# A change to a kernel

A Trainium2 kernel in raw Bass. Each change is traced through the code before it is run; then its result is given, and at the end why.

## The inputs

From the reference program:

~~~python
D_MODEL = 1024
BATCH = 1
SEQ = 128
DEPTH = 2
DEC_BATCH = 1
DEC_SEQ = 256
PAST_LEN = 128
GRID_W = 64
EPS = 1e-6
ROPE_BASE = 10000.0
N_EVEN = (DEPTH + 1) // 2
N_ODD = DEPTH // 2
DA_HEADS = 4
DA_DIM = 64
DA_WIDTH = DA_HEADS * 2 * DA_DIM
Q_BLOCK = 128
GLA_HEADS = 4
GLA_DK = 64
GLA_DV = 128
GLA_WIDTH = GLA_HEADS * GLA_DV
GLA_GATE_RANK = 16
GLA_TAU = 16.0
GLA_CHUNK = 64
MIX_WIDTH = DA_WIDTH + GLA_WIDTH
IN0_WIDTHS = (2 * DA_HEADS * DA_DIM, 2 * DA_HEADS * DA_DIM, DA_HEADS * 2 * DA_DIM,
              GLA_HEADS * GLA_DK, GLA_HEADS * GLA_DK, GLA_HEADS * GLA_DV, GLA_HEADS * GLA_DV,
              2 * GLA_GATE_RANK)
IN0_WIDTH = sum(IN0_WIDTHS)
S5_GROUP_CH = 16
S5_GROUPS = D_MODEL // S5_GROUP_CH
S5_P = 64
PEER_HEADS = 8
PEER_NKEYS = 128
PEER_N = PEER_NKEYS * PEER_NKEYS
PEER_QDIM = 256
PEER_TOPK = 16
PEER_TOKEN_BLOCK = 128
kernel_name = "hybrid_diffusion_prefix_step"
F32 = jnp.float32
~~~

The reference program's inputs, by name, type and shape:

~~~text
x_prompt: float32 [1, 128, 1024]
x_sample: float32 [1, 256, 1024]
cache_da_k: float32 [1, 1, 128, 8, 64]
cache_da_v: float32 [1, 1, 128, 4, 128]
state_gla: float32 [1, 1, 2, 4, 64, 128]
state_s5: float32 [1, 1, 2, 64, 64, 2]
c: float32 [1, 1024]
c_ctx: float32 [1024]
ada_w: float32 [2, 1024, 6144]
ada_b: float32 [2, 6144]
norm_g: float32 [2, 2, 1024]
final_norm_g: float32 [1024]
mix0_w_in: float32 [1, 1024, 3104]
mix0_w_out: float32 [1, 1024, 1024]
da_lam: float32 [1, 4, 64]
da_subln_g: float32 [1, 128]
gla_gate_up: float32 [1, 2, 16, 256]
gla_gate_bias: float32 [1, 2, 256]
gla_norm_g: float32 [1, 128]
s5_w_in: float32 [1, 1024, 1024]
s5_a_re: float32 [1, 2, 64, 64]
s5_a_im: float32 [1, 2, 64, 64]
s5_log_dt: float32 [1, 2, 64]
s5_b_re: float32 [1, 2, 64, 64, 16]
s5_b_im: float32 [1, 2, 64, 64, 16]
s5_c_re: float32 [1, 2, 64, 16, 64]
s5_c_im: float32 [1, 2, 64, 16, 64]
s5_d: float32 [1, 1024]
s5_w_out: float32 [1, 1024, 2048]
peer_w_query: float32 [2, 1024, 2048]
peer_sub_keys: float32 [2, 8, 2, 128, 128]
peer_u: float32 [2, 16384, 1024]
peer_v: float32 [2, 16384, 1024]
~~~

## The kernel

This version passes the check below. Parts that the changes do not touch are left out, as marked.

~~~python
import math
from contextlib import ExitStack
import numpy as np
import concourse.bass as bass
from concourse import mybir
from concourse.alu_op_type import AluOpType as ALU
ACT = mybir.ActivationFunctionType
F32 = mybir.dt.float32
F32R = mybir.dt.float32r
F16 = mybir.dt.float16
I32 = mybir.dt.int32
U32 = mybir.dt.uint32
X_AXIS = mybir.AxisListType.X
P = 128
D = 1024
KC = D // P
# ... lines 17 to 29 left out
MODS = 6 * KC
EARLY_MODS = 2 * KC
IN_ROWS, OUT_ROWS = 2 * KC + 2, KC - 2
LATE_MODS = 2 * MODS - EARLY_MODS - IN_ROWS - OUT_ROWS
CAND_LEN = [TOPK // (a + 1) for a in range(TOPK)]
# ... lines 35 to 74 left out
    def sb(self, name, shape, dt=F32):
        return self.mem.enter_context(self.nc.sbuf_tensor(f"{self.name}_{name}", shape, dt))
    def ps(self, name, shape):
        return self.mem.enter_context(self.nc.psum_tensor(f"{self.name}_{name}", shape, F32))
    def sem(self, name):
        return self.sems.new(f"{self.name}_{name}")
# ... lines 81 to 91 left out
    def __init__(self, eng, sem, base=0):
        self.eng, self.sem, self.base, self.n = eng, sem, base, 0
# ... lines 94 to 105 left out
def modulation(nc, sems, cx, d, sp5, y, first):
    NW = 3
    N = EARLY_MODS // 4
    with Stage(nc, sems, "mod") as s:
# ... lines 110 to 120 left out
        with nc.Block() as block:
# ... lines 122 to 164 left out
            def _(act):
# ... lines 166 to 169 left out
                for i in range(N):
# ... lines 171 to 173 left out
                    nc.scalar.activation(row[0:2, i % NW], acc[0:2, i % NW, :], ACT.Copy).then_inc(copied, 1)
# ... lines 175 to 230 left out
class First:
# ... lines 232 to 236 left out
    def load(self, sp, i):
        sp.dma_start(self.raw[i], self.tiles[i]).then_inc(self.loaded[i], 16)
    def high_part(self, act, i):
        act.wait_ge(self.loaded[i], 16)
        self.nc.scalar.activation(r32(self.hi[:, i]), self.raw[i], ACT.Copy).then_inc(self.high, 1)
# ... lines 242 to 263 left out
class S5Chain:
# ... lines 265 to 280 left out
    def curves(self, act):
# ... lines 282 to 288 left out
        nc.scalar.activation(self.tab.mag8.rearrange("p q d -> p (q d)"), self.t2[:], ACT.Exp, scale=float(CH)).then_inc(self.curved, 1)
# ... lines 290 to 311 left out
    def angles(self, dve):
# ... lines 313 to 318 left out
        dve.sem_inc(self.asked, 1)
# ... lines 320 to 327 left out
        dve.sem_inc(self.asked, 1)
# ... lines 329 to 353 left out
        both = lambda a: (a[:, 0], a[:, 1])
# ... lines 355 to 363 left out
        both = lambda a: (a[:, 0], a[:, 1])
# ... lines 365 to 390 left out
        both = lambda a: (a[:, 0], a[:, 1])
# ... lines 392 to 400 left out
    def inner(self, dve, dr):
# ... lines 402 to 406 left out
        dst = tuple(self.tab.wt[:, :, ri, dr * QUAD:(dr + 1) * QUAD, :] for ri in range(3))
# ... lines 408 to 412 left out
        dst = tuple(self.tab.vt[:, :, ri, dr * QUAD:(dr + 1) * QUAD, :] for ri in range(2))
# ... lines 414 to 416 left out
def norm(nc, sems, cx, name, hi, lo, layer=0, which=0, m=None, gate=None, final=None):
    with Stage(nc, sems, name) as s:
# ... lines 419 to 421 left out
        with nc.Block() as block:
# ... lines 423 to 436 left out
            def _(dve):
                st = Steps(dve, own)
                if m is None:
                    dve.sem_inc(ready, KC)
# ... lines 441 to 472 left out
class Norm:
    def __init__(self, nc, s, cx, hi, lo, layer, which, sq, h, root, rstd):
        self.nc, self.cx, self.hi, self.lo, self.layer, self.which = nc, cx, hi, lo, layer, which
# ... lines 476 to 486 left out
    def shifts(self, act, ss):
        nc, cx = self.nc, self.cx
        act.wait_ge(self.summed, 1)
        nc.scalar.activation(self.root, ss, ACT.Sqrt, bias=cx.eps[:, 0:1], scale=1.0 / D).then_inc(self.rooted, 1)
        for k in range(KC):
# ... lines 492 to 498 left out
            nc.scalar.activation(r32(self.hi[:, k]), self.h[:, k], ACT.Copy).then_inc(self.high, 1)
    def pieces(self, act):
        for k in range(KC):
            act.wait_ge(self.shifted, k + 1)
            self.nc.scalar.activation(r32(self.hi[:, k]), self.h[:, k], ACT.Copy).then_inc(self.high, 1)
    def lows(self, dve):
        nc, cx = self.nc, self.cx
# ... lines 506 to 515 left out
        nc, cx = self.nc, self.cx
# ... lines 517 to 525 left out
class Rows:
    AHEAD = 2
    def __init__(self, nc, s, cx, d, first, n, at, silu, ring, used):
        self.nc, self.cx, self.d, self.first, self.n, self.at = nc, cx, d, first, n, at
# ... lines 530 to 532 left out
    def begin(self, sp, kept=True):
        sp.dma_start(self.silu, self.d["silu" if kept else "cond_rows"]).then_inc(self.filled, 16)
    def load(self, sp, i):
        if i >= self.AHEAD:
            sp.wait_ge(self.used, i - self.AHEAD + 1)
        sp.dma_start(self.ring[:, i % self.AHEAD], self.d["ada_rows"][self.first + i]).then_inc(self.loaded[i % self.AHEAD], 16)
# ... lines 539 to 549 left out
def mix_input(nc, sems, cx, d, w_dram, hi, lo, y, v, tab, chain, first):
# ... lines 551 to 553 left out
    with Stage(nc, sems, "in0") as s:
# ... lines 555 to 568 left out
        rows = Rows(nc, s, cx, d, 0, IN_ROWS, EARLY_MODS, silu[:], ring[:], spare[:])
        def raw(i):
            return first.raw[i] if i < First.N else w[:, i % NW]
        with nc.Block() as block:
# ... lines 573 to 598 left out
            def _(pe):
                def product(i):
# ... lines 601 to 628 left out
            def _(act):
                def high_part(i):
# ... lines 631 to 636 left out
                    nc.scalar.activation(r32(wh[u]), raw(i), ACT.Copy).then_inc(high, 1)
                def place(m):
                    act.wait_ge(turned, m + 1)
                    nc.scalar.activation(v[:, :, m // 4, (m % 4) * P:(m % 4 + 1) * P], tr[:, m % 2, 0:T].rearrange("p (t c) -> p t c", t=NT), ACT.Copy).then_inc(placed, 1)
# ... lines 641 to 643 left out
                for i in range(N):
# ... lines 645 to 653 left out
                    nc.scalar.activation(out, acc[:, i % NW, 0:T], ACT.Copy).then_inc(copied, 1)
                    if i + NW < N:
                        high_part(i + NW)
                    if i == 4:
                        act.wait_ge(rows.filled, 16)
# ... lines 659 to 664 left out
            def _(dve):
# ... lines 666 to 672 left out
                for i in range(First.SPLIT, N):
# ... lines 674 to 685 left out
                    if i == 9:
                        chain.inner(dve, 1)
                        dve.sem_inc(chain.made, 1)
# ... lines 689 to 692 left out
class Ahead:
# ... lines 694 to 702 left out
    def load(self, sp, d, b):
        src = d["w_query"][self.layer, b:b + 1]
        sp.dma_start(self.ur[:, b], src.rearrange("a p k m -> p (a k) m")).then_inc(self.loaded[b], 16)
    def high_part(self, act, b):
        act.wait_ge(self.loaded[b], 16)
        self.nc.scalar.activation(r32(self.uh[:, b]), self.ur[:, b], ACT.Copy).then_inc(self.high, 1)
# ... lines 709 to 722 left out
def mix_output(nc, sems, cx, d, hi, lo, first, ahead):
    NW, N = 4, KC
    with Stage(nc, sems, "out0") as s:
# ... lines 726 to 735 left out
        rows = Rows(nc, s, cx, d, IN_ROWS, OUT_ROWS, EARLY_MODS + IN_ROWS, silu[:], ring[:], spare[:])
        def raw(i):
            return first.raw[i] if i < First.N else w[:, i % NW]
        with nc.Block() as block:
            @block.sync
            def _(sp):
                def load(i):
                    if i >= NW + First.N:
                        sp.wait_ge(split, i - NW - First.SPLIT + 1)
                    sp.dma_start(w[:, i % NW], d["w_out0"][i]).then_inc(loaded[i % NW], 16)
# ... lines 746 to 761 left out
            def _(dve):
# ... lines 763 to 792 left out
                dve.wait_ge(rows.used, OUT_ROWS)
# ... lines 794 to 816 left out
            def _(act):
                def high_part(i):
# ... lines 819 to 825 left out
                    nc.scalar.activation(r32(wh[u]), raw(i), ACT.Copy).then_inc(high, 1)
# ... lines 827 to 838 left out
def scan_output(nc, sems, cx, d, scanned, hi, lo, fin, ahead):
    NW, N = 4, 2 * KC
    with Stage(nc, sems, "out1") as s:
# ... lines 842 to 847 left out
        with nc.Block() as block:
# ... lines 849 to 912 left out
            def _(act):
                def high_part(i):
# ... lines 915 to 918 left out
                    nc.scalar.activation(r32(wh[:, u]), w[:, u], ACT.Copy).then_inc(high, 1)
# ... lines 920 to 960 left out
def attention(nc, sems, cx, d, y, v, o, cache):
# ... lines 962 to 965 left out
    with Stage(nc, sems, "att") as s:
# ... lines 967 to 978 left out
        with nc.Block() as block:
# ... lines 980 to 1067 left out
            def _(act):
# ... lines 1069 to 1071 left out
                nc.scalar.activation(kn[:].rearrange("p h k -> p (h k)"), tr[:, 0, :], ACT.Copy).then_inc(kcopied, 1)
# ... lines 1073 to 1080 left out
                def head_out(i):
                    h = items[i][0]
                    act.wait_ge(attended, i + 1)
                    nc.scalar.activation(o[:, h, :], ob[:, h % 2, 0:T], ACT.Copy).then_inc(ocopied, 1)
                exps(0)
                for i, (h, q) in enumerate(items):
# ... lines 1087 to 1091 left out
                    nc.scalar.activation(at[:, i % 2, 0:nk[i]], tr[:, i % 2, 0:nk[i]], ACT.Copy).then_inc(tcopied, 1)
# ... lines 1093 to 1095 left out
class Caches:
# ... lines 1097 to 1100 left out
        self.ga, self.gg = s.sb("ga", [P, 1]), s.sb("gg", [P, 1])
        self.attention, self.gla = s.sem("att_loaded"), s.sem("gla_loaded")
    def load(self, sp, d):
        sp.dma_start(self.lp[:], d["da_lam"]).then_inc(self.attention, 16)
        sp.dma_start(self.ck[:], d["cache_k"]).then_inc(self.attention, 16)
        sp.dma_start(self.cv[:], d["cache_v"]).then_inc(self.attention, 16)
        sp.dma_start(self.gu[:], d["gate_up"]).then_inc(self.gla, 16)
        sp.dma_start(self.gb[:], d["gate_bias"]).then_inc(self.gla, 16)
        sp.dma_start(self.s0[:], d["state_gla"]).then_inc(self.gla, 16)
        sp.dma_start(self.ga[:], d["subln_g"]).then_inc(self.gla, 16)
        sp.dma_start(self.gg[:], d["gla_g"]).then_inc(self.gla, 16)
def gla(nc, sems, cx, d, y, v, oa, o, hi, lo, cache, first):
# ... lines 1113 to 1116 left out
    with Stage(nc, sems, "gla") as s:
# ... lines 1118 to 1122 left out
        S = s.sb("S", [P, X, NCH, P])
# ... lines 1124 to 1128 left out
        ga, gg = s.sb("ga", [P, 1]), s.sb("gg", [P, 1])
# ... lines 1130 to 1135 left out
        scored, masked, outed, ocopied, stored = (s.sem(x) for x in ("scored", "masked", "o_done", "o_copied", "stored"))
# ... lines 1137 to 1142 left out
        rows = lambda hh: slice(64 * hh, 64 * hh + 64)
        with nc.Block() as block:
# ... lines 1145 to 1152 left out
            def _(pe):
# ... lines 1154 to 1183 left out
                def scores(i):
                    hp, t = pairs[i]
                    cols = slice(t * P, (t + 1) * P)
                    if i >= 2:
                        pe.wait_ge(masked, i - 1)
# ... lines 1189 to 1193 left out
                def outputs(i):
                    hp, t = pairs[i]
                    pe.wait_ge(masked, i + 1)
                    if hp and t == 0:
                        pe.wait_ge(ocopied, 2)
                    for hh in range(2):
                        h = 2 * hp + hh
                        pe.matmul(ob[:, hh, t * P:(t + 1) * P], v[:, t, 1, h * P:(h + 1) * P], ams[:, i % 2, hh], start=True, stop=False,
                                  skip_group_check=True)
                    for c in (2 * t, 2 * t + 1):
                        for dr in range(2):
                            x = 2 * dr + hp
                            for hh in range(2):
                                mm = pe.matmul(ob[:, hh, c * CHUNK:(c + 1) * CHUNK], S[rows(hh), x, c, :], qd[rows(hh), x, c * CHUNK:(c + 1) * CHUNK],
                                               start=False, stop=dr == 1, skip_group_check=True)
                    mm.then_inc(outed, 1)
# ... lines 1210 to 1243 left out
            def _(dve):
# ... lines 1245 to 1280 left out
                dve.sem_inc(cums, 1)
# ... lines 1282 to 1297 left out
                for i, (x, chunks, q, j) in enumerate(steps):
# ... lines 1299 to 1303 left out
                    dst = (sf, unread)[q][:, x, :] if last else S[:, x, chunks[q][j + 1], :]
                    vec.scalar_tensor_tensor(dst, S[:, x, c, :], el[:, x, c:c + 1], wk[:, i % 4, 0:P], ALU.mult, ALU.add).then_inc(folded, 1)
                def mask(i):
# ... lines 1307 to 1313 left out
                    vec.tensor_tensor(ams[:, i % 2], am[:, i % 2, 0], am[:, i % 2, 1], ALU.add).then_inc(masked, 1)
# ... lines 1315 to 1366 left out
            def _(act):
# ... lines 1368 to 1373 left out
                def pair_out(hp):
                    act.wait_ge(outed, NT * (hp + 1))
                    for hh in range(2):
                        nc.scalar.activation(o[:, 2 * hp + hh], ob[:, hh, 0:T], ACT.Copy).then_inc(ocopied, 1)
                    act.wait_ge(ocopied, 2 * hp + 2)
                    nc.scalar.activation(sqg[:, 2 * hp:2 * hp + 2], o[:, 2 * hp:2 * hp + 2], ACT.Square).then_inc(squared, 1)
                def high_part(k, x):
                    act.wait_ge(normed, k + 1)
                    nc.scalar.activation(r32(hi[:, k]), x, ACT.Copy).then_inc(high, 1)
# ... lines 1383 to 1396 left out
                for x in range(X):
                    act.wait_ge(turned, x + 1)
                    nc.scalar.activation(ken[:, x].rearrange("p t k -> p (t k)"), wk[:, x, 0:T], ACT.Copy).then_inc(tcopied, 1)
# ... lines 1400 to 1436 left out
def slots(eng, emit, looped=True):
# ... lines 1438 to 1467 left out
class Builds:
# ... lines 1469 to 1481 left out
    def load(self, sp, q):
        b, n = q % 2, QP * CH
        if q >= 2:
            sp.wait_ge(self.built, 4 * self.OPS * (q - 1))
        sp.dma_start(self.bc[:, b], self.d["s5_bc"][q]).then_inc(self.loaded[b], 16)
        sp.dma_start(self.tab[:, b, 0:3 * n], self.d["s5_tab"][:, q * 3 * n:(q + 1) * 3 * n]).then_inc(self.loaded[b], 16)
        sp.dma_start(self.tab[:, b, 3 * n:5 * n], self.d["s5_tab"][:, 3 * KC * n + q * 2 * n:3 * KC * n + (q + 1) * 2 * n]).then_inc(self.loaded[b], 16)
    def transfers(self, sp, n):
# ... lines 1490 to 1492 left out
        for u in range(self.UNITS):
            if n == self.slot_of(self.OPS * (u + 1) - 1) + 1:
                sp.wait_ge(self.built, self.OPS * (u + 1))
                sp.dma_start(self.d["s5_wv"][u], self.out[:, u % 2]).then_inc(self.stored, 16)
# ... lines 1497 to 1500 left out
    def operation(self, dve, i):
        v, (u, o) = self.nc.vector, divmod(i, self.OPS)
        q, kind, dr = u // 4, u // 2 % 2, u % 2
# ... lines 1504 to 1508 left out
        tables = lambda k: self.tab[:, b, (3 * kind + k) * n:(3 * kind + k + 1) * n].rearrange("p (g s) -> p g s", g=QP)[:, half].unsqueeze(3).to_broadcast(shape)
# ... lines 1510 to 1516 left out
        if o == 1:
            if u:
                dve.wait_ge(self.built, self.OPS * u)
            ins = v.tensor_tensor(part, chans(1), tables(1 if kind else 2), ALU.mult)
# ... lines 1521 to 1528 left out
        if o == 5:
            dve.wait_ge(self.built, self.OPS * u + 5)
            ins = v.tensor_tensor(im, im, part, ALU.subtract if kind else ALU.add)
# ... lines 1532 to 1539 left out
def mix_experts(nc, s, cx, d, layer, hi, lo, acc, ahead):
# ... lines 1541 to 1574 left out
    bank = s.ps("s", [P, 2, 512])
# ... lines 1576 to 1579 left out
    uload, vload, gload = ([s.sem(f"{k}{b}_loaded") for b in range(2)] for k in "uvg")
# ... lines 1581 to 1587 left out
        s.sem(x) for x in ("gates_applied", "v_high", "v_low", "w_high", "w_low", "valued"))
    gates_dram = d["gates"]
    with nc.Block() as block:
        @block.sync
        def _(sp):
            def table(block, b):
                src = d["peer_u"][layer, bass.ds(block, 1)]
                sp.dma_start(ur[:, b], src.rearrange("a p (k m) -> p (a k) m", k=KC)).then_inc(uload[b], 16)
            def value(n, b):
                src = d["peer_v"][layer, bass.ds(n, 1)]
                sp.dma_start(vr[:, b], src.rearrange("a p m -> p (a m)")).then_inc(vload[b], 16)
            def gate(n, b):
                src = gates_dram[:, :, bass.ds(n, 1), :]
                sp.dma_start(gr[:, b], src.rearrange("h p a c -> p h (a c)")).then_inc(gload[b], 16)
            sp.dma_start(keys[:], d["sub_keys"][layer]).then_inc(keys_loaded, 16)
            for b in range(2):
                sp.sem_inc(uload[b], 16)
            with sp.Fori(1, J // 2) as i:
                for b in range(2):
                    sp.wait_ge(ulow, i * 4 + 2 * b + 2)
                    src = d["w_query"][layer, bass.ds(i * 2 + b, 1)]
                    sp.dma_start(ur[:, b], src.rearrange("a p k m -> p (a k) m")).then_inc(uload[b], 16)
            sp.wait_ge(nm.ready, KC)
            sp.dma_start(d["x_kept"], cx.x[:]).then_inc(xkept, 16)
            with sp.Fori(0, (LOW + 2) // 2) as i:
# ... lines 1613 to 1655 left out
        def _(pe):
            def product(m, b, low, base, whole=False, first=False):
# ... lines 1658 to 1672 left out
            def early(m, b):
                product(m, b, ulow, m * 2 + 5)
# ... lines 1675 to 1681 left out
            def late(n):
                product(n + J, n % 2, ulow2, n - LOW + 1, whole=True)
# ... lines 1684 to 1692 left out
            pe.sem_inc(scored, 2)
            pe.sem_inc(valued, 2)
# ... lines 1695 to 1698 left out
            for j in range(J):
                product(j, j % 2, ulow, j * 2 + 5, first=j == 0)
# ... lines 1701 to 1703 left out
            with pe.Fori(0, LOW // 2) as i:
# ... lines 1705 to 1709 left out
            for k in range(3):
                for t in range(NT):
                    mm = pe.transpose(acc[:, 2 + k, t * P:(t + 1) * P], pick[:, k, t * P:(t + 1) * P], cx.ident)
# ... lines 1713 to 1721 left out
            def slot(z):
# ... lines 1723 to 1725 left out
                for t in range(NT):
                    w = slice(t * P, (t + 1) * P)
# ... lines 1728 to 1732 left out
                if z.has(RING):
                    product(z.n + (J + RING), b, ulow2, z.n + (RING - LOW + 1), whole=True)
            slots(pe, slot)
        @block.scalar
        def _(act):
            copy = ACT.Copy
# ... lines 1739 to 1757 left out
            def early(n):
                if n:
                    gelu(n + J - 1, 1 - n % 2, bass.ds(n - 1, 1))
                high(n + J + 1, 1 - n % 2, (n + J + 1) // 2, uhigh if n + 1 < LOW else uhigh2)
            def gates(c):
# ... lines 1763 to 1770 left out
                src = acc[:, 2 * (c % 3):2 * (c % 3) + 2, :].rearrange("p b (t k) -> p (b t) k", k=P)
                nc.scalar.activation(out, src, copy, scale=1.0 / GATE_SCALE).then_inc(evacd, 1)
                if at + CT == HALF:
                    act.wait_ge(evacd, c + 1)
                    dst = gates_dram[part]
                    if half == 0:
                        act.dma_start(dst, stg[:, 0]).then_inc(gst0, 16)
                    else:
                        act.dma_start(dst[:, 0:SOON], stg[:, 1, 0:SOON]).then_inc(gst1, 16)
# ... lines 1780 to 1783 left out
            act.sem_inc(drained, 2)
            act.sem_inc(uhigh, 4)
# ... lines 1786 to 1802 left out
            for k, dst in ((0, i1d), (1, i2d)):
                nc.scalar.activation(dst[:], acc[:, 2 + k, 0:T].unsqueeze(2).to_broadcast([P, T, 2]), copy).then_inc(taken, 1)
# ... lines 1805 to 1810 left out
            def value_high(z, ahead):
                b = (z.first + ahead) % 2
                act.wait_ge(vload[b], z.turn(ahead) * 16 + 16)
# ... lines 1814 to 1843 left out
        def _(pool):
            pool.sem_inc(ulow, 4 + 4)
            with pool.Fori(1, (J + LOW) // 2) as i:
# ... lines 1847 to 1851 left out
        def _(dve):
# ... lines 1853 to 1860 left out
            def find(j, half):
                for t in range(NT):
                    row = sc[:, j, t] if half == 0 else sc2[:, j % 2, t]
                    at = t * PH + j // 2, j % 2, slice(8 * half, 8 * half + 8)
                    st.done(v.max_index(ix[(slice(None),) + at], v16[(slice(None),) + at], row))
# ... lines 1866 to 1889 left out
            while a < TOPK:
                n = CAND_LEN[a]
                rows = CAND_LEN.count(n) if n <= 2 else 1
                out = cand[:, :, CAND_START[a]:CAND_START[a] + n * rows].rearrange("p h (r b) -> p h r b", r=rows)
                st.done(v.tensor_tensor(out, s1[:, :, a:a + rows].unsqueeze(3).to_broadcast([P, TH, rows, n]),
                                        s2[:, :, 0:n].unsqueeze(2).to_broadcast([P, TH, rows, n]), ALU.add))
                a += rows
# ... lines 1897 to 2014 left out
            dve.sem_inc(vlow, 2)
# ... lines 2016 to 2067 left out
def add_experts(nc, sems, cx, name, layer, acc):
    with Stage(nc, sems, name) as s:
# ... lines 2070 to 2072 left out
        with nc.Block() as block:
            @block.scalar
            def _(act):
                for n in range(2 * NT):
                    nc.scalar.activation(out[:, n // 2, (n % 2) * 512:(n % 2 + 1) * 512], acc[:, n, :], ACT.Copy).then_inc(copied, 1)
            @block.tensor
            def _(pe):
                for n in range(2 * NT):
# ... lines 2081 to 2083 left out
                    for j in range(4):
                        mm = pe.transpose(tr[:, n % 2, j * P:(j + 1) * P], out[:, n // 2, (4 * (n % 2) + j) * P:(4 * (n % 2) + j + 1) * P], cx.ident)
# ... lines 2086 to 2096 left out
CH = 8
GC = P // CH
MID = 4
NPAIR = 32
NPD = 2 * NPAIR
QUAD = 4
QP = 2 * QUAD
CP, CS = TP // CH, (T - TP) // CH
SLOTS = CP + CS + 2
SEQS = ((0, CP), (CP + 1, CS))
ROWS = SLOTS - 1
MIN_LOG = -10.0
def s5_input(nc, sems, cx, d, u, y, par):
    NW = 2
    with Stage(nc, sems, "in1") as s:
# ... lines 2112 to 2114 left out
        E = s.sb("E", [P, 2, NPD, CS])
        uq, U = s.sb("uq", [P, 2, CH, CP + CS]), s.sb("U", [CP + CS, 2, QP, CH, GC])
# ... lines 2117 to 2119 left out
        masked, split, summed, copied = (s.sem(x) for x in ("masked", "split", "summed", "copied"))
# ... lines 2121 to 2123 left out
        quads = lambda a: a.rearrange("p (q d j) n -> p q d j n", d=2, j=QUAD)
        def post_parts(dr, at, n):
            m = min(n + 1, CS)
            return (slice(at, at + m), slice(0, m), 1) if dr == 0 else (slice(at + n + 1 - m, at + n + 1), slice(0, m), -1)
        def pre_parts(dr, at, n):
            return (slice(at + 1, at + n + 1), slice(0, n), 1) if dr == 0 else (slice(at, at + n), slice(0, n), -1)
        with nc.Block() as block:
# ... lines 2131 to 2143 left out
            def _(pe):
                def product(i):
# ... lines 2146 to 2156 left out
                def turn(q):
# ... lines 2158 to 2160 left out
                    for st_ in range(CH):
                        mm = pe.matmul(pa[0:CP + CS, st_ // 4, (st_ % 4) * P:(st_ % 4 + 1) * P], uq[:, q % 2, st_], cx.ident, start=True, stop=True)
                    mm.then_inc(ut, 1)
                def chunk(q):
# ... lines 2165 to 2167 left out
                    for g in range(QP):
                        lhs = U[:, q % 2, g].rearrange("k s c -> k (s c)")
                        mm = pe.matmul(pb[:, q % 2, g * (CP + CS):(g + 1) * (CP + CS)], lhs, cx.ident[0:CP + CS, 0:CP + CS], start=True, stop=True)
                    mm.then_inc(ub, 1)
                nm.sums(pe, ss[:])
                for i in range(KC + 2):
                    if i < KC:
                        product(i)
# ... lines 2176 to 2180 left out
            def _(act):
                def group(q):
# ... lines 2183 to 2185 left out
                    for h_ in range(2):
                        src = pa[0:CP + CS, h_, :].rearrange("k (s g c) -> k s g c", s=CH // 2, g=QP)
                        ins = nc.scalar.activation(U[:, q % 2, :, h_ * CH // 2:(h_ + 1) * CH // 2, :].rearrange("k g s c -> k s g c"), src, ACT.Copy)
                    ins.then_inc(uu, 1)
                def place(q):
                    act.wait_ge(ub, q + 1)
                    src = pb[:, q % 2, 0:QP * (CP + CS)].rearrange("p (g k) -> p g k", g=QP)
                    dst = par.uc[:, q * QP:(q + 1) * QP, :]
                    nc.scalar.activation(dst[:, :, 1:CP + 1], src[:, :, 0:CP], ACT.Copy)
                    nc.scalar.activation(dst[:, :, CP + 2:SLOTS], src[:, :, CP:], ACT.Copy).then_inc(ucd, 1)
                nm.squares(act)
                nm.shifts(act, ss[:])
                for i in range(KC + 2):
                    if i < KC:
                        act.wait_ge(summed, i + 1)
                        nc.scalar.activation(u[:, i], acc[:, i % NW, 0:T], ACT.Copy).then_inc(copied, 1)
                    if 1 <= i <= KC:
                        group(i - 1)
                    if i < KC:
# ... lines 2205 to 2207 left out
                        nc.scalar.activation(uq[:, i % 2], u[:, i].rearrange("p (k s) -> p s k", s=CH), ACT.Copy).then_inc(uqc, 1)
# ... lines 2209 to 2211 left out
            def _(dve):
                v = nc.vector
                def parts(i):
# ... lines 2215 to 2217 left out
                    hi_part(nc, wh[:, i % NW], w[:, i % NW]).then_inc(masked, 1)
                    dve.wait_ge(masked, i + 1)
                    lo_part(nc, wl[:, i % NW], w[:, i % NW], wh[:, i % NW]).then_inc(split, 1)
                def before(dr):
                    for at, n in SEQS:
                        to, fr, way = pre_parts(dr, at, n)
                        for ri in range(2):
                            m8 = par.mag8[:, :, dr * QUAD:(dr + 1) * QUAD].unsqueeze(3).to_broadcast([P, KC, QUAD, n])
                            v.tensor_tensor(quads4(par.pre[:, :, ri], dr)[:, :, :, to], quads(E[:, ri])[:, :, dr, :, fr][:, :, :, ::way], m8, ALU.mult)
                def behind(dr):
                    for at, n in SEQS:
                        to, fr, way = post_parts(dr, at, n)
                        for ri in range(2):
                            v.tensor_copy(quads4(par.post[:, :, ri], dr)[:, :, :, to], quads(E[:, ri])[:, :, dr, :, fr][:, :, :, ::way])
# ... lines 2232 to 2252 left out
def quads4(a, dr):
    return a[:, :, dr * QUAD:(dr + 1) * QUAD, :]
def s5_scan(nc, sems, cx, d, u, par, y, fin):
    NQ, NSTATES = KC, 14
    with Stage(nc, sems, "s5") as s:
        W, V = s.sb("W", [P, 2, 2, QP, P]), s.sb("V", [P, 2, 2, QP, P])
        wa = s.sb("wa", [P, QP, P])
        WT = s.sb("WT", [P, 2, QP, P])
        MS = s.sb("MS", [P, QP, P])
        uq, ma = s.sb("uq", [P, 2, QP, SLOTS + 1]), s.sb("ma", [P, 2, 2, QUAD, SLOTS])
        W2 = QUAD * SLOTS
# ... lines 2264 to 2277 stand in the diff
            emit(0, 0, 0, True)
# ... lines 2279 to 2302 stand in the diff
                def states(n, b, st):
                    dve.wait_ge(xdone, n + 1)
                    xs = [X[:, ri, 0:2 * W2].rearrange("p (d w) -> p d w", d=2) for ri in range(2)]
                    for out, x, k in ((m1, 0, 0), (m2, 1, 1), (m3, 1, 0), (m4, 0, 1)):
                        ins = st.done(v.tensor_tensor(out[:], xs[x], rot(par.pre, n, k), ALU.mult))
                    st.settle()
                    dve.sem_inc(xread, 1)
                    st.done(v.tensor_tensor(bs[:, :, 0], m1[:], m2[:], ALU.add))
                    st.done(v.tensor_tensor(bs[:, :, 1], m3[:], m4[:], ALU.subtract))
                    st.settle()
                    for dr in range(2):
                        slot = CP + 1 if dr == 0 else SLOTS - 1
                        at = bass.ds(n * QP + dr * QUAD, QUAD)
                        st.done(v.tensor_copy(bs[:, dr].rearrange("p r (j n) -> p r j n", j=QUAD)[:, :, :, slot], par.z0[:, :, at]))
# ... lines 2317 to 2331 left out
                    if not isinstance(n, int) or n >= 2:
                        dve.wait_ge(sfc, n - 1)
                        dve.wait_ge(ysum, n - 1)
                    st.done(v.tensor_tensor(S[:, b, :, 0], m1[:], m2[:], ALU.subtract))
                    v.tensor_tensor(S[:, b, :, 1], m3[:], m4[:], ALU.add).then_inc(sdone, 1)
                    st.settle()
                def half(dr, out):
                    src = big[:].rearrange("p b (g m) -> p (b g) m", m=P)
                    return v.tensor_tensor(out[:], src, par.masks[:, dr].unsqueeze(1).to_broadcast([P, QP, P]), ALU.mult)
                def mask_first(n):
                    dve.wait_ge(product, n * 2 + 1)
                    half(0, MS).then_inc(masked, 1)
                def mask_second(n, st):
                    dve.wait_ge(product, n * 2 + 2)
                    st.done(half(1, wa))
# ... lines 2347 to 2355 stand in the diff
                        ins = v.scalar_tensor_tensor(o, a, par.dskip[:, bass.ds(n, 1)], src[:, rows], ALU.mult, ALU.add)
# ... lines 2357 to 2363 stand in the diff
                assert head.n == NSTATES, head.n
                def quad(n, b, turn_, more):
                    st = Steps(dve, own, n * (NSTATES + 1) + NSTATES)
                    mask_first(n)
# ... lines 2368 to 2374 stand in the diff
                a, b = par.last, SF
                x, y_ = m1[:].rearrange("p d w -> p (d w)")[:, 0:NPD], m2[:].rearrange("p d w -> p (d w)")[:, 0:NPD]
                v.tensor_tensor(x, a[:, 1], b[:, 1], ALU.mult)
                v.tensor_tensor(y_, a[:, 1], b[:, 0], ALU.mult)
                v.tensor_tensor(fin[:, 0], a[:, 0], b[:, 0], ALU.mult)
                st.done(v.tensor_tensor(fin[:, 1], a[:, 0], b[:, 1], ALU.mult))
# ... lines 2381 to 2386 stand in the diff
                    nc.scalar.activation(uq[:, b], par.uc[:, bass.ds(n * QP, QP), :], ACT.Copy).then_inc(uqd, 1)
                def decays(n):
                    for dr in range(2):
                        m8 = par.mag8[:, bass.ds(n, 1), dr * QUAD:(dr + 1) * QUAD]
                        for at, k in SEQS:
                            at = at + 1 - dr
                            src = m8.unsqueeze(3).to_broadcast([P, 1, QUAD, k]).rearrange("p a j k -> p (a j) k")
                            for ri in range(2):
                                ins = nc.scalar.activation(ma[:, dr, ri, :, at:at + k], src, ACT.Copy)
                    ins.then_inc(params, 1)
                def turn_copies(n):
                    for rnd in range(4):
                        act.wait_ge(turned, n * 4 + rnd + 1)
# ... lines 2400 to 2405 stand in the diff
                turn_copies(0)
                def quad(n, b, turn_, more):
                    if more:
                        inputs(n + 1, 1 - b)
                        turn_copies(n + 1)
                        act.wait_ge(hdone, n + 1)
                        decays(n + 1)
                    act.wait_ge(sdone, n + 1)
                    for dr in range(2):
                        slot = CP if dr == 0 else 0
                        src = S[:, b, dr].rearrange("p r (j n) -> p r j n", j=QUAD)[:, :, :, slot]
# ... lines 2417 to 2426 stand in the diff
                def turn(n, b, turn_):
                    pe.wait_ge(wload[b], turn_ * 32 + 32)
                    for rnd in range(4):
                        pe.wait_ge(wtc, n * 4 + rnd + 1)
                        ri, dr = rnd // 2, rnd % 2
                        for j in range(QUAD):
                            mm = pe.transpose(tp[:, rnd % 2, j * P:(j + 1) * P], W[:, b, ri, dr * QUAD + j, :], cx.ident)
                        mm.then_inc(turned, 1)
                def enter(n, b):
                    pe.wait_ge(wtc, n * 4 + 6)
                    pe.wait_ge(uqd, n + 1)
                    pe.wait_ge(xread, n + 1)
                    for g in range(QP):
                        dr, j = g // QUAD, g % QUAD
                        for gg in range(2):
                            rows = slice(64 * gg, 64 * gg + 64)
                            for ri in range(2):
                                mm = pe.matmul(X[rows, ri, g * SLOTS:(g + 1) * SLOTS], WT[:, ri, g, rows], uq[:, b, 2 * j + gg, dr:dr + SLOTS], start=True, stop=True)
                    mm.then_inc(xdone, 1)
                def local(n, b, dr):
                    if dr == 0:
                        pe.wait_ge(msdone, n + 1)
                    else:
                        pe.wait_ge(masked, n + 1)
                    for j in range(QUAD):
                        for gg in range(2):
                            rows = slice(64 * gg, 64 * gg + 64)
                            for ri in range(2):
                                mm = pe.matmul(big[:, gg, j * P:(j + 1) * P], W[rows, b, ri, dr * QUAD + j, :], V[rows, b, ri, dr * QUAD + j, :], start=ri == 0, stop=ri == 1)
                    mm.then_inc(product, 1)
# ... lines 2457 to 2478 stand in the diff
                        turn(n + 1, 1 - b, turn_)
                    local(n, b, 1)
                    if more:
                        enter(n + 1, 1 - b)
                    leave(n, b)
                    if more:
                        pe.wait_ge(vload[1 - b], turn_ * 32 + 32)
                turn(0, 0, 0)
                enter(0, 0)
                pe.wait_ge(vload[0], 32)
# ... lines 2489 to 2492 left out
class S5Parameters:
    def __init__(self, s):
# ... lines 2495 to 2497 left out
        self.pre, self.post = s.sb("pre", [P, KC, 2, QP, SLOTS]), s.sb("post", [P, KC, 2, QP, SLOTS])
        self.uc = s.sb("uc", [P, 2 * NPAIR, SLOTS + 1])
def build(nc, d):
    sems = Semaphores(nc)
    cx = Context()
    with Stage(nc, sems, "gates") as g:
        cx.chosen = [g.sb(x, [P, T, 2], F16) for x in ("i1", "i2", "gh", "gl")]
        cx.equal = g.sb("eq", [P, 2, CT, P], F16)
    with Stage(nc, sems, "g") as g:
        cx.x, cx.const = g.sb("x", [P, KC, T]), g.sb("const", [P, C_KEEP])
        cx.modT, cx.scale = g.sb("modT", [P, 2 * MODS, 2]), g.sb("scale", [P, 2, 2, KC, 2])
        cx.ones, cx.eps, cx.finalg = g.sb("ones", [P, P]), g.sb("eps", [P, 1]), g.sb("finalg", [P, KC])
        cx.iota, cx.decode = g.sb("iota", [P, P], F16), g.sb("decode", [P, 48], F16)
        fin = g.sb("fin", [P, 2, NPD])
        cx.ident = cx.const[:, C_ID:C_ID + P]
# ... lines 2513 to 2553 left out
def by_pair(a):
    a = a.reshape((2, KC, QUAD, 2, 64) + a.shape[3:])
    return np.ascontiguousarray(np.moveaxis(a, (3, 4, 1), (0, 1, 2)).reshape((P, KC, 2, QUAD) + a.shape[5:]))
def layouts(i):
# ... lines 2558 to 2563 left out
    rows = i["ada_w"].transpose(0, 2, 1).reshape(2 * MODS, P, D)
    d["ada_rows"] = np.ascontiguousarray(rows[EARLY_MODS:])
# ... lines 2566 to 2584 left out
    d["s5_par"] = np.stack([by_pair(a).reshape(P, NPD) for a in (i["s5_a_re"][0], i["s5_a_im"][0], dt)], 1)
    d["state_s5"] = np.stack([by_pair(i["state_s5"][0, 0, ..., r]).reshape(P, NPD) for r in range(2)], 1)
    d["s5_d"] = on_partitions(i["s5_d"][0])
    bc = [i["s5_b_re"][0], i["s5_b_im"][0], i["s5_c_re"][0].transpose(0, 1, 3, 2), i["s5_c_im"][0].transpose(0, 1, 3, 2)]
    bc = np.stack([by_pair(a).reshape(P, KC, QP, GC) for a in bc], 2)
    d["s5_bc"] = np.ascontiguousarray(bc.transpose(1, 0, 2, 3, 4))
    step = np.arange(P) // GC
# ... lines 2592 to 2597 left out
    d["peer_v"] = np.ascontiguousarray(i["peer_v"].reshape(2, NKEYS, NKEYS, D).transpose(0, 2, 1, 3))
    return d
OUTS = {"y": (P, KC, T), "new_k": (P, HEADS, P), "new_v": (P, 512), "new_gla": (P, 4, P), "new_s5": (P, 2, NPD)}
def kernel(**inputs):
    import concourse.bacc as bacc
    from concourse.bass_utils import run_bass_kernel_spmd
    nc = bacc.Bacc("TRN2", target_bir_lowering=False, num_devices=1)
    arrays = layouts({k: np.asarray(v) for k, v in inputs.items()})
    d = {k: nc.dram_tensor(f"in_{k}", a.shape, F32, kind="ExternalInput").ap() for k, a in arrays.items()}
    d.update({k: nc.dram_tensor(f"out_{k}", s, F32, kind="ExternalOutput").ap() for k, s in OUTS.items()})
# ... lines 2608 to 2613 stand in the diff
    r = run_bass_kernel_spmd(nc, [{f"in_{k}": a for k, a in arrays.items()}], core_ids=[0]).results[0]
    y = r["out_y"].transpose(2, 1, 0).reshape(T, D)
    s5 = r["out_new_s5"].reshape(2, 64, 2, KC, 2, QUAD)
    return (
        y[None, :TP], y[None, TP:],
        r["out_new_k"].reshape(1, 1, P, 2 * HEADS, 64),
        r["out_new_v"].reshape(1, 1, P, HEADS, P),
        r["out_new_gla"].transpose(1, 0, 2).reshape(1, 1, 2, HEADS, 64, P),
        np.ascontiguousarray(s5.transpose(4, 3, 5, 0, 1, 2)).reshape(1, 1, 2, 64, 64, 2),
    )
~~~

## The check

Each version is built for the chip and then run in the instruction-level simulator with its race detector on. The run must end, and the outputs must be finite and agree with the reference within bounds. A version can fail by a data race, a semaphore race, a deadlock, NaN or inf, wrong values, a read of memory that it has not written, or a refusal by the build. The simulator fills memory that was never written with NaN and refuses most reads of bytes that still belong to an earlier tile.

## Change 1, to the kernel above

~~~diff
--- before.py
+++ after.py
@@ -2264,14 +2264,16 @@
         m1, m2, m3, m4 = (s.sb(n, [P, 2, W2]) for n in ("m1", "m2", "m3", "m4"))
         bs, H = (s.sb(n, [P, 2, 2, W2]) for n in ("bs", "H"))
         S = s.sb("S", [P, 2, 2, 2, W2])
-        Y, SF = s.sb("Y", [ROWS, CH, QP, GC]), s.sb("SF", [P, 2, NPD])
+        Y, SF = s.sb("Y", [P, 2, QP, ROWS]), s.sb("SF", [P, 2, NPD])
+        ys = s.sb("ys", [P, 2, CH * ROWS])
         tp, big, X, yp = (s.ps(n, [P, 2, 512]) for n in ("tp", "big", "X", "yp"))
         wload, vload = ([s.sem(f"{x}{b}_loaded") for b in range(2)] for x in "wv")
         own = s.sem("dve")
         turned, wtc, uqd, params = (s.sem(n) for n in ("w_turned", "wt_copied", "u_copied", "params"))
         xdone, xread, hdone, sdone, sfc = (s.sem(n) for n in ("x", "x_read", "h", "s", "s_last_copied"))
-        product, masked, msdone, ysum, ycopied, yturned, ydone, zeroed = (s.sem(n) for n in (
-            "m_product", "m_first", "m_masked", "y_sum", "y_copied", "y_turned", "y_done", "zeroed"))
+        product, masked, msdone, ysum, ycopied, ydone, zeroed = (s.sem(n) for n in (
+            "m_product", "m_first", "m_masked", "y_sum", "y_copied", "y_done", "zeroed"))
+        ystored, yback = ([s.sem(f"{x}{b}") for b in range(2)] for x in ("y_stored", "y_back"))
         def rot(tab, n, k):
             return tab[:, bass.ds(n, 1), k].rearrange("p a (d j) n -> p (a d) (j n)", d=2)
         def quads_in(eng, emit):
@@ -2279,24 +2281,33 @@
             with eng.Fori(0, NQ // 2 - 1) as i:
                 for b in range(2):
                     emit(i * 2 + (b + 1), 1 - b, i + 1, True)
-            emit(NQ - 1, 1, 0, False)
+            emit(NQ - 1, 1, NQ // 2, False)
         with nc.Block() as block:
             @block.sync
             def _(sp):
                 def load(n, b, kind, to, sem):
                     for dr in range(2):
-                        src = d["s5_wv"][bass.ds(n * 4 + (2 * kind + dr), 1)]
                         sp.dma_start(to[:, b, :, dr * QUAD:(dr + 1) * QUAD, :].rearrange("p r g m -> p r (g m)"),
-                                     src.rearrange("a p r g m -> p (a r) (g m)")).then_inc(sem[b], 16)
+                                     d["s5_wv"][n * 4 + 2 * kind + dr].rearrange("p r g m -> p r (g m)")).then_inc(sem[b], 16)
                 for b in range(2):
                     load(b, b, 0, W, wload)
                     load(b, b, 1, V, vload)
-                with sp.Fori(1, NQ // 2) as i:
-                    for b in range(2):
-                        sp.wait_ge(product, i * 4 + (2 * b - 2))
-                        load(i * 2 + b, b, 0, W, wload)
-                        sp.wait_ge(ysum, i * 2 + (b - 1))
-                        load(i * 2 + b, b, 1, V, vload)
+                for n in range(NQ):
+                    b = n % 2
+                    if n + 2 < NQ:
+                        sp.wait_ge(product, n * 2 + 2)
+                        load(n + 2, b, 0, W, wload)
+                        sp.wait_ge(ysum, n + 1)
+                        load(n + 2, b, 1, V, vload)
+                    sp.wait_ge(ycopied, n + 2)
+                    sp.dma_start(d["s5_y"][n], Y[:, b]).then_inc(ystored[b], 16)
+                    sp.wait_ge(ystored[b], n // 2 * 16 + 32)
+                    if n >= 2:
+                        sp.wait_ge(ydone, n - 1)
+                    for g in range(QP):
+                        rows = slice(g * GC, (g + 1) * GC)
+                        sp.dma_start(ys[rows, b].rearrange("c (t k) -> c t k", t=CH),
+                                     d["s5_y"][n].rearrange("(t c) g k -> c t g k", t=CH)[:, :, g % 2 * QUAD + g // 2]).then_inc(yback[b], 16)
             @block.vector
             def _(dve):
                 v = nc.vector
@@ -2347,9 +2358,9 @@
                     st.settle()
                     dve.wait_ge(masked, n + 1)
                     v.tensor_tensor(MS[:], MS[:], wa[:], ALU.add).then_inc(msdone, 1)
-                def outputs(n):
-                    dve.wait_ge(yturned, n + 1)
-                    src = yp[:, 0, 0:CH * ROWS].rearrange("p (t k) -> p k t", t=CH)
+                def outputs(n, b, turn_):
+                    dve.wait_ge(yback[b], turn_ * 16 * QP + 16 * QP)
+                    src = ys[:, b].rearrange("p (t k) -> p k t", t=CH)
                     for at, rows in ((0, slice(0, CP)), (TP, slice(CP + 1, ROWS))):
                         toks = slice(at, at + (rows.stop - rows.start) * CH)
                         a, o = (z[:, bass.ds(n, 1), toks].rearrange("p a (k t) -> p (a k) t", t=CH) for z in (u, y))
@@ -2357,7 +2368,6 @@
                     ins.then_inc(ydone, 1)
                 v.memset(ma[:], 0.0).then_inc(zeroed, 1)
                 dve.sem_inc(msdone, 1)
-                dve.sem_inc(ydone, 1)
                 dve.sem_inc(xread, 1)
                 head = Steps(dve, own, 0)
                 states(0, 0, head)
@@ -2368,7 +2378,8 @@
                     mask_second(n, st)
                     if more:
                         states(n + 1, 1 - b, st)
-                    outputs(n)
+                    if not isinstance(n, int) or n > 0:
+                        outputs(n - 1, 1 - b, turn_ - 1)
                 quads_in(dve, quad)
                 dve.wait_ge(sfc, NQ)
                 st = Steps(dve, own, NQ * (NSTATES + 1))
@@ -2381,6 +2392,7 @@
                 st.settle()
                 v.tensor_tensor(fin[:, 0], fin[:, 0], x, ALU.subtract)
                 v.tensor_tensor(fin[:, 1], fin[:, 1], y_, ALU.add)
+                outputs(NQ - 1, 1, NQ // 2 - 1)
             @block.scalar
             def _(act):
                 def inputs(n, b):
@@ -2400,6 +2412,9 @@
                         ri, dr = rnd // 2, rnd % 2
                         nc.scalar.activation(WT[:, ri, dr * QUAD:(dr + 1) * QUAD, :].rearrange("p j m -> p (j m)"), tp[:, rnd % 2, :], ACT.Copy).then_inc(wtc, 1)
                 act.sem_inc(wtc, 2)
+                act.sem_inc(ycopied, 1)
+                for b in range(2):
+                    act.sem_inc(ystored[b], 16)
                 inputs(0, 0)
                 act.wait_ge(zeroed, 1)
                 decays(0)
@@ -2417,10 +2432,8 @@
                         ins = nc.scalar.activation(SF[:, :, bass.ds(n * QP + dr * QUAD, QUAD)], src, ACT.Copy)
                     ins.then_inc(sfc, 1)
                     act.wait_ge(ysum, n + 1)
-                    for gg in range(2):
-                        src = yp[0:ROWS, gg, :].rearrange("k (j t c) -> k j t c", j=QUAD, t=CH)
-                        dst = Y[:].rearrange("k t (j w) c -> k w j t c", w=2)[:, gg]
-                        nc.scalar.activation(dst, src, ACT.Copy).then_inc(ycopied, 1)
+                    act.wait_ge(ystored[b], (turn_ - b) * 16 + 16)
+                    nc.scalar.activation(Y[:, b].rearrange("p (w j) k -> p w (j k)", w=2), yp[:, :, 0:QUAD * ROWS], ACT.Copy).then_inc(ycopied, 1)
                 quads_in(act, quad)
             @block.tensor
             def _(pe):
@@ -2457,22 +2470,18 @@
                 def leave(n, b):
                     pe.wait_ge(msdone, n + 2)
                     pe.wait_ge(sdone, n + 1)
-                    pe.wait_ge(ydone, n + 1)
+                    pe.wait_ge(ycopied, n + 1)
                     for j in range(QUAD):
-                        o = [yp[0:ROWS, gg, j * P:(j + 1) * P] for gg in range(2)]
+                        o = [yp[:, gg, j * ROWS:(j + 1) * ROWS] for gg in range(2)]
                         for gg in range(2):
-                            pe.matmul(o[gg], uq[:, b, 2 * j + gg, 1:1 + ROWS], MS[:, gg * QUAD + j, :], start=True, stop=False)
+                            pe.matmul(o[gg], MS[:, gg * QUAD + j, :], uq[:, b, 2 * j + gg, 1:1 + ROWS], start=True, stop=False)
                         for dr in range(2):
                             for ri in range(2):
                                 for gg in range(2):
                                     rows = slice(64 * gg, 64 * gg + 64)
                                     st = S[rows, b, dr, ri, j * SLOTS + dr:j * SLOTS + dr + ROWS]
-                                    mm = pe.matmul(o[gg], st, V[rows, b, ri, dr * QUAD + j, :], start=False, stop=dr == 1 and ri == 1)
+                                    mm = pe.matmul(o[gg], V[rows, b, ri, dr * QUAD + j, :], st, start=False, stop=dr == 1 and ri == 1)
                     mm.then_inc(ysum, 1)
-                    pe.wait_ge(ycopied, n * 2 + 2)
-                    for t in range(CH):
-                        mm = pe.matmul(yp[:, 0, t * ROWS:(t + 1) * ROWS], Y[:, t].rearrange("k g c -> k (g c)"), cx.ident[0:ROWS, 0:ROWS], start=True, stop=True)
-                    mm.then_inc(yturned, 1)
                 def quad(n, b, turn_, more):
                     local(n, b, 0)
                     if more:
@@ -2608,6 +2617,7 @@
     d["s5_tab"] = nc.dram_tensor("s5_tab", (P, S5Tables.KEPT + S5Tables.ROT), F32).ap()
     d["silu"] = nc.dram_tensor("silu", (P, 2, D), F32).ap()
     d["s5_wv"] = nc.dram_tensor("s5_wv", (Builds.UNITS, P, 2, QUAD, P), F32).ap()
+    d["s5_y"] = nc.dram_tensor("s5_y", (KC, P, QP, ROWS), F32).ap()
     d["x_kept"] = nc.dram_tensor("x_kept", (P, KC, T), F32).ap()
     d["gates"] = nc.dram_tensor("gates", (2 * NT, P, NKEYS, P // 2), F32).ap()
     build(nc, d)
~~~

### Trace

1. Hunks in order.
 - Allocations: Y becomes [128,2,8,49] and ys [128,2,392] is new. `yturned` goes; `ystored[2]` and `yback[2]` arrive.
 - `quads_in`: the last emit gets turn 4 instead of 0.
 - Sync queue: a static loop over n loads W/V, stores Y to DRAM and reads it back as ys.
 - Vector: `outputs` takes (n, b, turn_), reads ys, runs one quad late, and runs once more at the end. The seed of `ydone` goes.
 - Scalar: seeds `ycopied` by 1 and each `ystored` by 16; one copy from yp to Y per quad.
 - Tensor: `leave` swaps its operands, its output is [128,49], and the turning matmuls go.
 - Host: `s5_y` (8,128,8,49) is new.

2. Sizes. T = 384, CP = 16, CS = 32, SLOTS = 50, ROWS = 49. Y was 8·8·16·4 = 4096 bytes per partition and is now 2·8·49·4 = 3136; ys adds 3136. Growth is 2176 bytes. This stage's own buffers total about 81,600 bytes; the outer total cannot be formed because several buffers are left out. PSUM stays at four tensors of two banks, eight in all. Semaphores grow by three net. Nothing printed puts either at a limit.

3. Is the swapped product the same one? Old: `uq[...,1:1+ROWS]` stationary and MS moving gave [49,128]. New: MS slice [K=128, M=128] stationary and uq [K=128, N=49] moving gives the transpose. For the state terms V[rows] is [64,128] and S[rows] is [64,49], both starting at partition 0 or 64. The output is `yp[:, gg, j*ROWS:(j+1)*ROWS]`, at most column 196 of bank gg. Shapes agree.

4. Does `start=True` for j=1 destroy j=0? It clears the written bits of the bank, not the data, and the j=0 group of that bank has already issued its last matmul. The interleaved gg groups are in different banks. Row tiles 0-63 and 64-127 write separate banks, and the K=128 matmul spans both row tiles. No partial sum is lost.

5. Layout. The copy takes `yp[:, :, 0:QUAD*ROWS]`, [128,2,196], into Y[:, b] as `p w (j k)`, also [128,2,196]; slot index is 4·gg + j. Partition is t·16 + c, as the old `k (j t c)` view of the same columns showed. The old Y had g = 2j + w, and its turned result lay at partition 16g + c, column 49t + k. Readback for g uses `g % 2 * QUAD + g // 2`: g=0 gives 0, g=1 gives 4, g=5 gives 4+2 = 6 (w=1, j=2), g=7 gives 7. The source `(t c) g k -> c t g k` indexed so is [16,8,49]; the destination is 16 partitions × (8,49). DVE's view `p (t k) -> p k t` matches. All 128 partitions of ys are written by the eight transfers, so DVE reads no unwritten bytes. Columns of yp above 196 are never read.

6. `ycopied`. Seed 1; the copy of n brings n+2. `leave(0)` waits 1, `leave(3)` waits 4 (copy of 2 finished), `leave(7)` waits 8. This orders yp's rewrite after the Scalar read of both banks. Sync waits n+2 before storing: 2 for n=0, 9 for n=7. Reached exactly.

7. `ystored`. Scalar waits `(turn_ - b) * 16 + 16`: n=0 (b 0, turn 0) 16; n=1 (b 1, turn 1) 16; n=2 (b 0, turn 1) 32; n=3 (b 1, turn 2) 32; n=7 (b 1, turn 4) 64. Supply on buffer 1 before n=7 is 16 + stores of 1, 3, 5 = 64. The new turn 4 is needed here; Tensor uses its turn only under `more`, false for the last quad. Sync waits 32 at n=0, 80 at n=7, each the full sum of seed and stores.
 Can the Scalar seed and DMA increments mix wrongly? The first store follows `ycopied` ≥ 2, whose activation follows the seed in the Scalar queue; a wait of 32 needs both parts. The Trainium skill's DMA page warns that a DMA's semaphore should be zero at first use, while `sp.sem_inc(uload[b], 16)` in this passing kernel seeds one in the same way by value. The counts admit no partial completion, since each wait equals everything issued so far on that buffer.

8. `yback`. Eight transfers give 128 per quad. DVE at quad 1 calls outputs(0, 0, 0), waits 128; quad 2 calls outputs(1, 1, 0), waits 128; quad 3 calls outputs(2, 0, 1), waits 256; quad 7 calls outputs(6, 0, 3), waits 512; the tail calls outputs(7, 1, 3), waits 512. Four uses per buffer supply 512. Could quad n+2's transfers fill quad n's count? Sync for n+2 first waits `ydone` ≥ n+1, i.e. outputs(n) done, which already waited for quad n's full count. The DMA page's warning on sharing a semaphore between transfers in flight is met, since the total is always awaited.

9. `ydone` without its seed: outputs(m) brings m+1. Sync at n≥2 waits n-1, so outputs(n-2) has read ys[:, b] before it is overwritten. The only Tensor wait on it was replaced by `ycopied`.

10. DRAM order. The readback must not start before the store lands, because the queue alone gives no order. `sp.wait_ge(ystored[b], n // 2 * 16 + 32)` waits for all of it. The `s5_y[n]` planes are separate.

11. Prefetch. The old loads of n' waited `product` 2n'-2 and `ysum` n'-1; the new ones for n+2 wait 2n+2 and n+1, the same values. `s5_wv[n*4+2*kind+dr]` is the same block with the unit dimension dropped.

12. Is there a cycle? Tensor quad n needs W of n+1, loaded in Sync iteration n-1, after iteration n-2 completes. Iteration n-2 needs copy n-2 and outputs(n-4), the latter in DVE quad n-3: all earlier. DVE outputs(n-1) in quad n needs Sync iteration n-1, which needs `leave(n-1)`, copy n-1, and outputs(n-3) from DVE quad n-2. `leave(n-1)` needs msdone n+1 and sdone n, both earlier in DVE order. At the end, iteration 7 needs outputs(5), in DVE quad 6, and copy 7; the tail outputs(7) follows. No wait points forward.

13. What did the removed `yturned` wait cover besides yp? S's reuse has explicit waits `sfc` and `ysum`. MS is rewritten after `product` 2(n+1)+1, whose matmul follows `leave(n)` on the in-order Tensor queue. big has msdone/masked, X has xread. uq[1-b] is rewritten in Scalar quad n after Scalar waited `ysum` ≥ n in quad n-1. Each keeps a direct wait.

14. Weighing. Riskiest is the readback into ys through DRAM, closed by the full `ystored` wait before it, `ydone` before overwrite and the 128-multiples of `yback`. Layout and counts agree on first, middle and last trips. What remains is the unseen SBUF total and the detector's view of a seed from another engine. The forecast is a pass.

Verdict before the run: it passes the check (chance of passing: 86 in 100).

### Result

The version passed the check.

## Why change 1 passed

A near version failed with a data race:

~~~text
PsumBankConflict: PSUM bank conflict (core 0): PE WRITE(s5_yp) and the earlier Activation READ(s5_yp) both use PSUM bank 6, partitions 0-31, and nothing orders them: the earlier instruction is Activation instruction #1062 and engine PE is only synchronized with Activation instructions through #1059.
Prior Instruction I-12521 : ACT Activation wait:S[s5_y_stored0]>=R[Activation_tmp_12518] out=[dt.float32@s5_Y_set:[[784, 128], [1, 392]]] in=[dt.float32@s5_yp_set:[[1024, 128], [512, 2], [1, 196]], 0, 1, 0] func=ActivationFunctionType.Copy  update:S[s5_y_copied]++1
[cut]
~~~

From that version to this one:

~~~diff
--- before.py
+++ after.py
@@ -2300,5 +2300,5 @@
                         sp.wait_ge(ysum, n + 1)
                         load(n + 2, b, 1, V, vload)
-                    sp.wait_ge(ycopied, n + 3)
+                    sp.wait_ge(ycopied, n + 2)
                     sp.dma_start(d["s5_y"][n], Y[:, b]).then_inc(ystored[b], 16)
                     sp.wait_ge(ystored[b], n // 2 * 16 + 32)
@@ -2413,5 +2413,5 @@
                         nc.scalar.activation(WT[:, ri, dr * QUAD:(dr + 1) * QUAD, :].rearrange("p j m -> p (j m)"), tp[:, rnd % 2, :], ACT.Copy).then_inc(wtc, 1)
                 act.sem_inc(wtc, 2)
-                act.sem_inc(ycopied, 2)
+                act.sem_inc(ycopied, 1)
                 for b in range(2):
                     act.sem_inc(ystored[b], 16)
@@ -2434,5 +2434,5 @@
                     act.wait_ge(ysum, n + 1)
                     act.wait_ge(ystored[b], (turn_ - b) * 16 + 16)
-                    nc.scalar.activation(Y[:, b].rearrange("p (w j) k -> p w (j k)", w=2), yp[:, :, b * QUAD * ROWS:(b + 1) * QUAD * ROWS], ACT.Copy).then_inc(ycopied, 1)
+                    nc.scalar.activation(Y[:, b].rearrange("p (w j) k -> p w (j k)", w=2), yp[:, :, 0:QUAD * ROWS], ACT.Copy).then_inc(ycopied, 1)
                 quads_in(act, quad)
             @block.tensor
@@ -2473,5 +2473,5 @@
                     pe.wait_ge(ycopied, n + 1)
                     for j in range(QUAD):
-                        o = [yp[:, gg, (b * QUAD + j) * ROWS:(b * QUAD + j + 1) * ROWS] for gg in range(2)]
+                        o = [yp[:, gg, j * ROWS:(j + 1) * ROWS] for gg in range(2)]
                         for gg in range(2):
                             pe.matmul(o[gg], MS[:, gg * QUAD + j, :], uq[:, b, 2 * j + gg, 1:1 + ROWS], start=True, stop=False)
~~~

`yp` is the tightest place. `leave(n)` writes it and Scalar then copies it into `Y`, with one set of columns used every quad. `pe.wait_ge(ycopied, n + 1)` with the seed `act.sem_inc(ycopied, 1)` keeps this right. The copy of quad m brings the count to m+2, so `leave(n)` starts only after the copy of quad n-1.

The near version seeded 2 and alternated column halves, `(b * QUAD + j) * ROWS`. There the copy of m brings m+3, so the same wait needs only the copy of n-2. In the last quad `leave(n)` could write columns 196 to 391 while Scalar read 0 to 195. The columns are disjoint, but each `gg` half lies in one 2 KiB bank.

The message names bank 6, partitions 0-31, and the Activation copy with `[1, 196]` as the earlier read. The PE write is likely the next quad's `leave`. The rule is from the PSUM page and the message agrees: two engines must be ordered per bank and quadrant, not per address.

The readback is also closed. The store completes under `n // 2 * 16 + 32`, `ys` is reused only after `ydone` reaches n-1, and each `yback` wait is the full multiple of 128.

The trace in hindsight. The forecast was right. Step 6 decided it: seed 1 makes `leave(3)` wait for the copy of quad 2, and it notes that the Scalar read of both banks is ordered before the rewrite. It did not spell out that disjoint columns would not help. Recounted: 2176 bytes of growth, 81,600 bytes for the stage, `ystored` 64 and 80 at quad 7, `yback` 512 at the tail. The pass settles two doubts step 14 left: the SBUF total, which rested on left-out buffers, fits, and the detector accepts the `ystored` seed from Scalar. Behaviour on a chip is not run.

To carry over. When a PSUM hand-off between TensorE and ScalarE is reseeded or double-buffered, work out which copy the wait guarantees, and check that the two buffers differ in bank or quadrant, not just in columns.
